# A change to a kernel

A Trainium2 kernel in Tile. Each change is traced through the code before it is run; then its result is given, and at the end why.

## The inputs

From the reference program:

~~~python
D_MODEL = 1024
BATCH = 1
SEQ = 1024
DEPTH = 1
GDN_HEADS = 4
GDN_HEAD_DIM = 128
GDN_WIDTH = GDN_HEADS * GDN_HEAD_DIM
GDN_CONV = 4
GDN_CHUNK = 64
DIL_HEADS = 8
DIL_HEAD_DIM = 64
DIL_WIDTH = DIL_HEADS * DIL_HEAD_DIM
DIL_PATTERNS = ((128, 1), (512, 4), (2048, 16))
BAND_BLOCK = 128
MIX_WIDTH = GDN_WIDTH + DIL_WIDTH
IN_COLS = 3 * GDN_WIDTH + GDN_WIDTH + 2 * GDN_HEADS + 3 * DIL_WIDTH
D_FF = 2816
FFN_CONV = 3
EPS = 1e-6
kernel_name = "hymba_gdn_dilated_convffn"
_drawn_inputs = setup_inputs
def setup_inputs(seed: int = 0) -> dict:
    key = jax.random.key(seed)
    ks = jax.random.split(key, 14)
    f32 = jnp.float32
    x = jax.random.normal(ks[0], (BATCH, SEQ, D_MODEL), f32)
    norm1_w = 1.0 + 0.02 * jax.random.normal(ks[1], (DEPTH, D_MODEL), f32)
    w_in = jax.random.normal(ks[2], (DEPTH, D_MODEL, IN_COLS), f32) * D_MODEL ** -0.5
    conv_qkv_w = jax.random.normal(ks[3], (DEPTH, GDN_CONV, 3 * GDN_WIDTH), f32) * GDN_CONV ** -0.5
    a_log = jnp.log(jax.random.uniform(ks[4], (DEPTH, GDN_HEADS), f32, 1.0, 16.0))
    dt = jnp.exp(jax.random.uniform(ks[5], (DEPTH, GDN_HEADS), f32, math.log(1e-3), math.log(1e-1)))
    dt_bias = dt + jnp.log(-jnp.expm1(-dt))
    gdn_norm_w = 1.0 + 0.02 * jax.random.normal(ks[6], (DEPTH, GDN_HEAD_DIM), f32)
    w_out = jax.random.normal(ks[7], (DEPTH, MIX_WIDTH, D_MODEL), f32) * MIX_WIDTH ** -0.5
    norm2_w = 1.0 + 0.02 * jax.random.normal(ks[8], (DEPTH, D_MODEL), f32)
    w_up = jax.random.normal(ks[9], (DEPTH, D_MODEL, 2 * D_FF), f32) * D_MODEL ** -0.5
    ffn_conv_w = jax.random.normal(ks[10], (DEPTH, FFN_CONV, 2 * D_FF), f32) * FFN_CONV ** -0.5
    w_down = jax.random.normal(ks[11], (DEPTH, D_FF, D_MODEL), f32) * D_FF ** -0.5
    final_norm_w = 1.0 + 0.02 * jax.random.normal(ks[12], (D_MODEL,), f32)
    return {"x": x, "norm1_w": norm1_w, "w_in": w_in, "conv_qkv_w": conv_qkv_w,
            "a_log": a_log, "dt_bias": dt_bias, "gdn_norm_w": gdn_norm_w, "w_out": w_out,
            "norm2_w": norm2_w, "w_up": w_up, "ffn_conv_w": ffn_conv_w, "w_down": w_down,
            "final_norm_w": final_norm_w}
def setup_inputs(seed=0):
    import zlib
    import numpy as np
    out = dict(_drawn_inputs(seed))
    spreads = {}
    factors = {'norm1_w': 3.633, 'gdn_norm_w': 6.476, 'norm2_w': 12.03, 'final_norm_w': 8.342}
    for name, (base, spread) in spreads.items():
        noise = np.random.default_rng([zlib.crc32(name.encode()), seed]).standard_normal(out[name].shape)
        drawn = base * np.exp(spread * noise) if base else spread * noise
        out[name] = __import__('jax').numpy.asarray(drawn.astype(out[name].dtype))
    for name, factor in factors.items():
        out[name] = (out[name] * factor).astype(out[name].dtype)
    return out
~~~

## The kernel

This version passes the check below. Parts that the changes do not touch are left out, as marked.

~~~python
import numpy as np
from contextlib import ExitStack
import concourse.bass as bass
import concourse.tile as tile
from concourse import mybir
F32 = mybir.dt.float32
F32R = mybir.dt.float32r
AF = mybir.ActivationFunctionType
OP = mybir.AluOpType
AX = mybir.AxisListType
PSUM = bass.MemoryType.PSUM
DRAM = bass.MemoryType.DRAM
P = 128
S = 1024
KT = 8
H = 4
NCH = 8
FT = 22
NEG = -1.0e30
APART = 0.5
KSLACK = 1.0
EPS = 1e-6
SLOTS = {"kT": 2, "kU": 2, "dv": 2, "dw": 2, "kt": 4, "uy": 5, "qa": 4, "ev": 2, "go": 2, "Xa": 7, "Xb": 9}
TURNS = {"kT*": ("kT", "kU"), "dv*": ("dv", "dw"), "X": ("Xa",) * 7 + ("Xb",) * 9}
HTAGS = ("kU", "kU", "dw", "dw", "kt", "kt", "kt", "kt", "uy", "uy", "uy", "uy", "uy", "qa", "qa", "qa", "qa",
         "ev", "ev", "go", "go") + ("Xa",) * 7
R1TAGS = ("kU", "kt", "qa", "uy", "kt", "qa", "uy", "ev", "kU", "dw", "uy")
R2TAGS = ("kt", "kt", "uy", "uy", "qa", "qa", "ev", "go", "go", "dw", "Xa")
PTAGS = ("Xb",) * 9 + ("Xa",) * 2
TOKEN = "pe"
SLACK = 3.0
HOP = 0.5
ASLACK = 1.2
MSLACK = 1.5
PSLACK = 0.5
TSLACK = -1.0, -0.6
URGENT = 400
MGAP = 0.6
DENSE = ([("k", 3), ("a", 0, 0), ("a", 0, 1)] + [(c, h) for h in range(4) for c in "qv"] + [("a", 0, 2)]
         + [("a", p, i) for p in (1, 2, 3) for i in range(3)] + [("z", h) for h in range(4)])
class Weave:
    def __init__(self):
        self.pe = 0.0
        self.free = {}
        self.ready = {}
        self.made = {}
        self.used = {}
        self.rings = {}
        self.streams = []
        self.done = set()
    def add(self, level, gen):
        self.streams.append([self.pe, level, len(self.streams), gen])
    def slot(self, tile, tag, bufs):
        ring = self.rings.setdefault(tag, [])
        name = tile.tensor.name
        self.ready[name] = self.used.get(ring[-bufs], 0.0) if len(ring) >= bufs else 0.0
        ring.append(name)
        return tile
    def slot_free(self, tag, bufs):
        ring = self.rings.get(tag, [])
        return self.used.get(ring[-bufs], 0.0) - self.pe if len(ring) >= bufs else 0.0
    def account(self, engine, us, outs, ins, lag):
        names = [a.tensor.name for a in outs + ins]
        free = max(self.free.get(engine, 0.0), self.pe)
        t = max([free] + [d.get(n, 0.0) for n in names for d in (self.ready, self.made)]) + us
        self.free[engine] = free + us
        for n in names:
            self.used[n] = max(self.used.get(n, 0.0), t + lag)
        for a in outs:
            self.ready[a.tensor.name] = t + lag
    def product(self, us, out, *ins):
        names = [a.tensor.name for a in ins] + [out.tensor.name]
        self.pe = max([self.pe] + [self.ready.get(n, 0.0) for n in names]) + us
        for n in names:
            self.used[n] = max(self.used.get(n, 0.0), self.pe + 0.25)
        self.made[out.tensor.name] = self.pe + 0.25
    def need(self, *tiles, slack=0.0):
        return max([0.0] + [self.ready.get(t.tensor.name, 0.0) for t in tiles]) - self.pe + slack
    def until(self, name):
        while name not in self.done:
            yield 0.3
    def run(self):
        idle = 0
        while self.streams:
            ready = [s for s in self.streams if s[0] <= self.pe]
            if not ready:
# ... lines 87 to 98 left out
class Engine:
    def __init__(self, wv, eng, name, fixed, per, lag=0.28, first=None):
        self.args = wv, eng, name, fixed, per, lag, first
    def __getattr__(self, op):
        wv, eng, name, fixed, per, lag, first = self.args
        def call(*a, **kw):
            aps = [x for x in a + tuple(kw.values()) if hasattr(x, "tensor")]
            acc = [kw["accum_out"]] if "accum_out" in kw else []
            n = float(np.prod(aps[0].shape[1:]))
            us = 0.3 + 0.165 * n if kw.get("op") == OP.pow else fixed + per * n
            if "func" not in kw and acc and name == "scalar" and a[2] == AF.Square:
                us += 0.15
            wv.account(name, us, aps[:1] + acc, aps[1:], lag)
            if first is None:
                return getattr(eng, op)(*a, **kw)
            with first(offset=URGENT):
                return getattr(eng, op)(*a, **kw)
        return call
def hybrid_layer(tc, I, out):
    nc = tc.nc
    wv = Weave()
    ve = Engine(wv, nc.vector, "vector", 0.07, 0.00105)
    ac = Engine(wv, nc.scalar, "scalar", 0.12, 0.00085)
    uv = Engine(wv, nc.vector, "vector", 0.07, 0.00105, first=tc.high_priority)
    ua = Engine(wv, nc.scalar, "scalar", 0.12, 0.00085, first=tc.high_priority)
    po_ = Engine(wv, nc.gpsimd, "gpsimd", 0.15, 0.0021)
    sy = Engine(wv, nc.sync, "sync", 0.05, 0.00142, 2.2)
    es = ExitStack()
    cp = es.enter_context(tc.tile_pool(name="cp", bufs=1))
    wp = es.enter_context(tc.tile_pool(name="wp", bufs=1))
    lp = es.enter_context(tc.tile_pool(name="lp", bufs=1))
    sp = es.enter_context(tc.tile_pool(name="sp", bufs=1))
    pp_ = es.enter_context(tc.tile_pool(name="pp", bufs=2, space=PSUM))
    dp = es.enter_context(tc.tile_pool(name="dp", bufs=1, space=DRAM))
    def tile_(pool, shape, dt, name, tag, bufs):
        return wv.slot(pool.tile(list(shape), dt, name=name, tag=tag, bufs=bufs), tag, bufs)
    turns = {}
    def A(name, tag, dt=F32, shape=(P, 1024)):
        if tag in TURNS:
            i = turns[tag] = turns.get(tag, -1) + 1
            tag = TURNS[tag][i % len(TURNS[tag])]
        return tile_(lp, shape, dt, name, tag, SLOTS[tag])
    def X(name, dt=F32R):
        return A(name, "X", dt)
    def const(name, shape, src=None):
        t = cp.tile(list(shape), F32, name=name)
        if src is not None:
            sy.dma_start(t, src)
        return t
    order = mybir.DependencyInfo(mybir.DependencyClass.NoSync, mybir.DependencyReason.DATA)
    def after(inst, anchor, reason="keeps a slot free until it is needed"):
        tc.add_manual_dep(inst.ins, anchor.ins.name, order, reason=reason)
    def mm(dst, lhs, rhs, us, start=True, stop=True, **kw):
        tc.stamp_issue_order_token(nc.tensor.matmul(dst, lhs, rhs, start=start, stop=stop, **kw).ins, TOKEN)
        wv.product(us, dst, lhs, rhs)
    def tp(dst, src):
        tc.stamp_issue_order_token(nc.tensor.transpose(dst, src, ident).ins, TOKEN)
        wv.product(0.11, dst, src)
    def mm3(dst, lhs, rhs, first, last, **kw):
        us = 0.2135 * rhs[0].shape[-1] / 512
        mm(dst, lhs[0], rhs[0], us, first, False, **kw)
        mm(dst, lhs[0], rhs[1], us, False, False, **kw)
        mm(dst, lhs[1], rhs[0], us, False, last, **kw)
    def split(src, hi, lo):
        ac.activation(hi, src, AF.Copy)
        return ve.tensor_tensor(lo, src, hi.bitcast(F32), op=OP.subtract)
    def raw_weight(src, n=1024):
        st = tile_(wp, [P, n], F32, "wst", "wst", 2)
        sy.dma_start(st, src)
        return st
    lows_made = []
    def weight(src, n=1024, st=None):
        if st is None:
            st = raw_weight(src, n)
        hi = tile_(wp, [P, n], F32R, "whi", "whi", 2)
        lo = tile_(wp, [P, n], F32R, "wlo", "wlo", 2)
        lows_made.append(split(st, hi, lo))
        return hi, lo
    def wk(src, st=None):
        return [t.rearrange("p (k m) -> p k m", k=KT) for t in weight(src, st=st)]
    n1 = const("n1", [P, KT], I["n1"])
    mhalf = const("mhalf", [P, NCH])
    ve.memset(mhalf, -0.5)
    phalf = const("phalf", [P, NCH])
    ve.memset(phalf, 0.5)
    def rsqrt(dst, src, n):
        po_.tensor_tensor(dst, src, mhalf[:, :n], op=OP.pow)
    mixer = dp.tile([8, P, S], F32, name="mixer")
    mdram = dp.tile([H, 32, 1024], F32, name="mdram")
    gdram = dp.tile([NCH * H, P], F32, name="gdram")
    xdram = dp.tile([H, 32, 1024], F32, name="xdram")
    xtdram = dp.tile([H, 32, 1024], F32, name="xtdram")
    apark = dp.tile([4, 3, P, S], F32, name="apark")
    qpark = dp.tile([H, P, S], F32, name="qpark")
    atpark = dp.tile([H, P, S], F32, name="atpark")
    xpark = dp.tile([KT, P, S], F32, name="xpark")
    upark = dp.tile([FT, P, S], F32, name="upark")
    def bank(tag, name="ps"):
        return tile_(pp_, (P, 512), F32, name, tag, 2)
    def next_bank(tag, *tiles, slack=0.0):
        while max(wv.need(*tiles), wv.slot_free(tag, 2)) + slack > 1e-3:
            yield max(wv.need(*tiles), wv.slot_free(tag, 2)) + slack
        return bank(tag)
    def half(i):
        return slice(i * 512, i * 512 + 512)
    def v8(t):
        return t.rearrange("p (c t) -> p c t", c=NCH)
# ... lines 206 to 210 left out
    def split_x(xt, k, sl):
        hi, lo = xs[k]
        ac.activation(hi[:, sl], xt[:, sl], AF.Copy, scale=n1[:, k:k + 1])
        ve.scalar_tensor_tensor(lo[:, sl], xt[:, sl], n1[:, k:k + 1], hi[:, sl].bitcast(F32), op0=OP.mult,
                                op1=OP.subtract)
    def squares(k):
        sqs[k] = A("sq", "qa")
        ac.activation(sqs[k], xts[k], AF.Square)
        if k == 1:
            ve.tensor_tensor(acc, sqs[0], sqs[1], op=OP.add)
        elif k > 1:
            inst = ve.tensor_tensor(acc, acc, sqs[k], op=OP.add)
            if k == 6:
                after(inst, first_lo, "the products wait for these weights")
    sqs = {}
    for k in range(KT):
        xt = A("xt", ("kT*", "dv*")[k % 2])
        xts.append(xt)
        if k % 2 == 0:
            wst = tile_(wp, [P, 2, 384], F32, "wst", "wst", 2)
            whi, wlo = [A(nm, "uy", F32R, (P, 2, 384)) if k < 4 else A(nm, "kt", F32R, (P, 2, 384))
                        for nm in ("whi", "wlo")]
            wk0.append((whi, wlo))
        xs.append((X("xhi"), X("xlo")))
        if k == 0:
            sy.dma_start(wst[:, 0, :], I["w0"][0, :, 0])
# ... lines 237 to 243 left out
        else:
            if k % 2 == 0:
                sy.dma_start(wst, I["w0"][k // 2])
            parts = [half(0), half(1)] if k == 1 else [slice(0, S)]
            for sl in parts:
                sy.dma_start(xt[:, sl], I["xT"][k * P:(k + 1) * P, sl])
# ... lines 250 to 256 left out
    squares(KT - 1)
    ident = const("ident", [P, P], I["ident"])
    ones = const("ones", [P, 8])
    ve.memset(ones, 1.0)
# ... lines 261 to 264 left out
    gnw = const("gnw", [P, 1], I["gnw"])
    alog = const("alog", [P, H], bass.AP(tensor=I["a_log"].tensor, offset=I["a_log"].offset, ap=[[0, P], [1, H]]))
    dtb = const("dtb", [P, H], bass.AP(tensor=I["dt_bias"].tensor, offset=I["dt_bias"].offset, ap=[[0, P], [1, H]]))
    gw2 = const("gw2", [P, 1])
    ve.tensor_scalar(gw2, gnw, 0.5, None, op0=OP.mult)
    wba = tile_(sp, [P, KT, 32], F32, "wba", "t1", 1)
    po_.memset(wba, 0.0)
    sy.dma_start(wba[:, :, :8], I["wba"])
    ve.tensor_tensor(wba[:, :, :8], wba[:, :, :8], n1[:, :, None].to_broadcast([P, KT, 8]), op=OP.mult)
    barow = A("barow", "go")
    wbank = bank("atr", "warm")
    for _ in range(13):
        mm(wbank[:, :P], warm, warm, 0.3)
    pst = [bank(t) for t in ("hf", "asc", "ch") for _ in range(2)]
    def first():
        for k in range(KT):
            w = wk0[k // 2]
            for i in range(6) if k > 1 else (0, 2, 4, 1, 3, 5):
                yield wv.need(*xs[k], *w)
                m, h = divmod(i, 2)
                wm = [t[:, k % 2, m * P:(m + 1) * P] for t in w]
                mm3(pst[i], wm, [t[:, half(h)] for t in xs[k]], k == 0, k == KT - 1)
        wv.done.add("first")
    rst = const("rst", [P, NCH])
    rstdB = const("rstdB", [P, S])
    def norms():
        yield wv.need(acc, slack=8.0)
        ssp = yield from next_bank("atr", acc)
        for c in range(NCH):
            mm(ssp[:, c:c + 1], acc[:, c * P:(c + 1) * P], ones[:, :1], 0.215)
# ... lines 295 to 300 left out
        for h in range(2):
            if h:
                yield wv.need(rstdB, slack=0.3)
            pb = yield from next_bank("atr")
            for c in range(4):
                i = 4 * h + c
                tp(pb[:, c * P:(c + 1) * P], rst[:, i:i + 1].to_broadcast([P, P]))
            ve.tensor_copy(rstdB[:, half(h)], pb)
        wv.done.add("norms")
    beta = sp.tile([P, NCH, H], F32, name="beta")
    gc = sp.tile([P, NCH, H], F32, name="gc")
    ngam = sp.tile([P, NCH, H], F32, name="ngam")
    ngc = sp.tile([P, NCH, H], F32, name="ngc")
    def gates():
# ... lines 315 to 322 left out
        yield wv.need(barow, slack=2.0)
        pt = yield from next_bank("atr", barow)
# ... lines 325 to 329 left out
        ba = sp.tile([P, NCH, 8], F32, name="ba")
# ... lines 331 to 335 left out
        zt = sp.tile([P, NCH, H], F32, name="zt")
        ve.tensor_tensor(zt, ba[:, :, H:], dtb[:, None, :].to_broadcast([P, NCH, H]), op=OP.add)
        az = sp.tile([P, NCH, H], F32, name="az")
# ... lines 339 to 342 left out
        ea = sp.tile([P, H], F32, name="ea")
        ac.activation(ea, alog, AF.Exp)
        g = sp.tile([P, NCH, H], F32, name="g")
        ve.scalar_tensor_tensor(g, az, -1.0, ea[:, None, :].to_broadcast([P, NCH, H]), op0=OP.mult,
                                       op1=OP.mult)
        pt = yield from next_bank("atr", g)
# ... lines 349 to 358 left out
        wv.done.add("gates")
    def scaled(pair, name, by_class=False, tag="ev", t=None, hs=(0, 1)):
        if t is None:
            t = A(name, tag)
        for h in hs:
            sl = half(h)
            if by_class:
                ve.tensor_tensor(t[:, sl].rearrange("p (n c u) -> p n u c", n=4, c=4),
                                        pair[h].rearrange("p (n u c) -> p n u c", n=4, c=4),
                                        rstdB[:, sl].rearrange("p (n u c) -> p n u c", n=4, c=4), op=OP.mult)
            else:
                ve.tensor_tensor(t[:, sl], pair[h], rstdB[:, sl], op=OP.mult)
        return t
# ... lines 372 to 375 left out
        ac.activation(y, xr, AF.Copy, scale=gcw[:, j, 3:4])
# ... lines 377 to 384 left out
        th = ac.activation(xr, y, AF.Tanh, scale=0.5)
        klast.append(ve.scalar_tensor_tensor(y, xr, 1.0, y, op0=OP.add, op1=OP.mult))
        kends[j - 4] = th, klast[-1]
        return y
    put_off = []
    def gate(og, xr, anchor=None):
        y = A("zz", "ev")
        insts = [ac.activation(y, xr, AF.Tanh, scale=0.5),
                 ve.scalar_tensor_tensor(y, y, 1.0, xr, op0=OP.add, op1=OP.mult),
                 ve.tensor_tensor(og, og, y, op=OP.mult)]
        last["og"] = insts[2:]
        if anchor is not None:
            after(insts[0], anchor[0], "the softmax goes first")
            after(insts[1], anchor[1], "the softmax goes first")
    def small(name, bufs=2):
        return tile_(sp, (P, NCH), F32, name, name, bufs)
    G = [dict() for _ in range(H)]
    T = {}
    gated = {}
    def first_keys():
        xr = [scaled(pst[2 * h:2 * h + 2], "xr", tag=("ev", "ev", "qa")[h]) for h in range(3)]
        for h in range(3):
            T["k", h] = conv_silu(xr[h], 4 + h, "kT", "kT*")
            wv.add(3, kprep(h))
            yield wv.need(T["k", h])
    def dense():
# ... lines 411 to 457 left out
        wv.done.add("dense")
    def tokens(src, dst, scale=None, ss=None):
        for hh in range(2):
            pt = yield from next_bank("atr", src)
# ... lines 462 to 477 left out
        kT = T["k", h]
# ... lines 479 to 483 left out
        rows = gdram.rearrange("(c h) t -> h c t", h=H)[h]
# ... lines 485 to 497 left out
        yield wv.need(kT, slack=SLACK + 1.5 * (h == 0))
# ... lines 499 to 522 left out
        d.update(kT=kT, dec=dec, ge=ge, nk=nk, bp=bp, ke=ke, um=um)
# ... lines 524 to 529 left out
        yield wv.need(qT, slack=SLACK)
# ... lines 531 to 535 left out
        at = A("at", "qa", shape=(P, NCH, P))
# ... lines 537 to 551 left out
    def vprep(h, vT):
        yield from wv.until(("q", h))
        yield wv.need(vT, slack=SLACK)
        G[h]["vtok"] = yield from tokens(vT, A("vtok", ("dv", "dw")[h % 2]), G[h]["nk"])
        wv.done.add(("v", h))
# ... lines 557 to 580 left out
    def apart():
        while wv.pe < mlast[0] + MGAP:
            yield mlast[0] + MGAP - wv.pe
    def merge(pair, anchor):
        tag = ("asc", "ch")[pair]
        yield wv.need(xdram)
# ... lines 587 to 616 left out
        yield wv.need(y1p, w1, slack=MSLACK)
# ... lines 618 to 630 left out
        lo, up = slice(0, 64), slice(64, 128)
# ... lines 632 to 659 left out
    def chain_load(h, s):
        t = A("qat", "go" if s == 1 and h < 2 else "qa", shape=(P, 2, 512))
        sy.dma_start(t[:, 0, :], qpark[h][:, half(s)])
        sy.dma_start(t[:, 1, :], atpark[h][:, half(s)])
        return t
    ct = []
    def chain(h):
# ... lines 667 to 670 left out
        kT, ktok, vtok, yt, ge, rq, gq, ke = [d[n] for n in ("kT", "ktok", "vtok", "yt", "ge", "rq", "gq", "ke")]
        if not ct:
            ct.append(A("ct", "uy", shape=(P, 8, P)))
        sts = ct[0][:, 2 * h:2 * h + 2, :]
        qa = chain_load(h, 0)
        ps = bank(("asc", "ch")[h // 2])
        ms = small("ms", 4)
        tg = str(h)
        st = None
        for c in range(NCH):
            cs = slice(c * P, (c + 1) * P)
            if c == 2 and h < 2:
                qb = chain_load(h, 1)
            if c == 3 and h >= 2:
                yield from wv.until(("c", h - 2, 3))
                qb = chain_load(h, 1)
            if c == 4:
                qa = qb
            qT, at = [qa[:, i, (c % 4) * P:(c % 4 + 1) * P] for i in range(2)]
            if c == 0:
                r = vtok[:, cs]
                yield wv.need(ps, vtok, yt)
            else:
                yield wv.need(ps, st, slack=HOP)
                mm(ps[:, 0:P], kT[:, cs], st, 0.215)
                r = tile_(sp, [P, P], F32, "r", "r" + tg, 1)
                uv.scalar_tensor_tensor(r, ps[:, 0:P], ngam[:, c, h:h + 1], vtok[:, cs], op0=OP.mult, op1=OP.add)
                yield wv.need(r, slack=HOP)
            mm(ps[:, P:2 * P], yt[:, c, :], r, 0.215)
            w = tile_(sp, [P, P], F32, "w", "w" + tg, 1)
            if c < NCH - 1:
                wke = tile_(sp, [P, P], F32, "wke", "r" + tg, 1)
                uv.tensor_scalar(wke, ps[:, P:2 * P], ke[:, c:c + 1], None, op0=OP.mult)
            ua.activation(w, ps[:, P:2 * P], AF.Copy)
            if c < NCH - 1:
                yield wv.need(wke, slack=HOP)
                mm(ps[:, 2 * P:3 * P], ktok[:, cs], wke, 0.215)
                sn = sts[:, c % 2, :]
                if c == 0:
                    uv.tensor_copy(sn, ps[:, 2 * P:3 * P])
                else:
                    uv.scalar_tensor_tensor(sn, st, ge[:, c:c + 1], ps[:, 2 * P:3 * P], op0=OP.mult, op1=OP.add)
            yield wv.need(w, qa, slack=HOP)
            po = yield from next_bank("atr")
            if c:
                mm(po[:, P:2 * P], qT, st, 0.215)
            mm(po[:, :P], at, w, 0.215)
            ua.activation(vtok[:, cs], po[:, :P], AF.Copy, scale=rq[:, c:c + 1])
            if c:
                uv.scalar_tensor_tensor(vtok[:, cs], po[:, P:2 * P], gq[:, c:c + 1], vtok[:, cs], op0=OP.mult,
                                        op1=OP.add)
            if c < NCH - 1:
                st = sn
            osq = tile_(sp, [P, P], F32, "osq", "osq", 1)
            ua.activation(osq, vtok[:, cs], AF.Square, accum_out=ms[:, c:c + 1])
            wv.done.add(("c", h, c))
        uv.tensor_scalar(ms, ms, 1.0 / 128, EPS, op0=OP.mult, op1=OP.add)
        rsqrt(ms, ms, NCH)
        po_.tensor_tensor(v8(vtok), v8(vtok), ms[:, :, None].to_broadcast([P, NCH, P]), op=OP.mult)
        wv.add(1, finish(h, vtok))
    def finish(h, osb):
        for hh in range(2):
            pt = yield from next_bank("atr", osb, slack=0.8)
            for c in range(4):
                i = 4 * hh + c
                tp(pt[:, c * P:(c + 1) * P], osb[:, i * P:(i + 1) * P])
            ot = tile_(sp, [P, 512], F32, "ot", "t2", 2)
            ac.activation(ot, pt, AF.Copy, scale=gw2)
            sy.dma_start(mixer[h][:, half(hh)], ot)
        wv.done.add(("o", h))
    def by_block(t):
        return t.rearrange("p (n c u) -> p n c u", n=NCH, c=4)
    def att_load(pi):
        qT, kT, vT = [A(nm, "uy") for nm in ("qT", "kT", "vT")]
        for i, t in ((2, vT), (0, qT), (1, kT)):
            sy.dma_start(t, apark[pi, i])
        return qT, kT, vT
    def att_values(vT):
        vn, vc = A("vn", "kt"), A("vc", "kt")
        for hh in range(2):
            pt = yield from next_bank("atr", vT, slack=ASLACK * (hh == 0))
            for c in range(4):
                i = 4 * hh + c
                tp(pt[:, c * P:(c + 1) * P], vT[:, i * P:(i + 1) * P])
            ac.activation(vn[:, half(hh)], pt, AF.Copy)
        queue = wv.free["sync"]
        for c in range(4):
            for n in range(4):
                sy.dma_start(vc[32 * n:32 * n + 32].rearrange("u (c b d) -> u c b d", c=4, b=2)[:, c],
                             vn[32 * c:32 * c + 32].rearrange("u (b n d) -> u n b d", b=2, n=4)[:, n])
        wv.ready[vc.tensor.name] = max(wv.pe, wv.ready[vn.tensor.name]) + 6.0
        wv.free["sync"] = max(wv.pe, queue) + 1.6
        return vn, vc
    HALVES = (slice(0, 64), slice(64, 128))
    CBLOCKS = (0, 0, 1, 1, 1, 1, 2, 2)
    def attention():
# ... lines 767 to 776 left out
        def mask(n):
            i, o, step, w, m = ((0, 128, 128, 128, 1), (0, 0, 256, 256, 1), (0, 0, 128, 128, 3), (0, 384, 128, 128, 3),
                                (1, 0, 128, 128, 3), (1, 384, 192, 128, 3), (1, 0, 736, 256, 2), (1, 0, 704, 256, 2))[n]
            t = mks[i]
            return bass.AP(tensor=t.tensor, offset=t.offset + o, ap=[t.ap[0], [step, m], [1, w]]), m
        def scores(pair):
            for it, tag in zip(pair, ("asc", "atr")):
                it["k0"] = max(it["n"] - 1, 0) * P
                it["n1"] = (it["n"] + 1) * P - it["k0"]
                it["wd"] = it["n1"] + P * it["nb"]
                it["ps"] = [bank(tag) for _ in range(2)]
            yield wv.need(*pair[0]["ps"], *pair[1]["ps"], pair[0]["q"], pair[0]["k"])
            for it in pair:
                n, k0, n1_ = it["n"], it["k0"], it["n1"]
                for e, er in enumerate(HALVES):
                    mm(it["ps"][e][:, :n1_], it["q"][er, n * P:(n + 1) * P], it["k"][er, k0:k0 + n1_], 0.00085 * n1_)
            for it in pair:
                n, n1_, wd = it["n"], it["n1"], it["wd"]
                for c in range(4 if it["nb"] else 0):
                    o = slice(32 * c, 32 * c + 32)
                    for e, er in enumerate(HALVES):
                        mm(it["ps"][e][o, n1_:wd].rearrange("p (n u) -> p n u", u=32),
                           it["q"][er, n * P + 32 * c:n * P + 32 * c + 32], by_block(it["k"])[er, :4 * it["nb"], c, :],
                           0.00022 * (wd - n1_), tile_position=(64 * e, 32 * c))
                ends = softmax(it)
            while put_off:
                gate(*put_off.pop(0), ends)
        def softmax(it):
            pss, wd = it.pop("ps"), it["wd"]
            sm = it["sm"] = A("sm", "dv*", shape=(P, 2, 512))
            mx = tile_(sp, [P, 4], F32, "mx", "mx", 4)
            mn, den = mx[:, :2], mx[:, 2:]
            mv, m = mask(it["n"])
            return normalise(pss, wd, sm, mn, den, mv, m)
        def normalise(pss, wd, sm, mn, den, mv, m):
            for e in range(2):
                uv.tensor_tensor_reduce(out=sm[:, e, :wd].rearrange("p (a b) -> p a b", a=m),
                                        in0=pss[e][:, :wd].rearrange("p (a b) -> p a b", a=m), in1=mv, scale=-0.125,
                                        scalar=-NEG, op0=OP.add, op1=OP.min, accum_out=mn[:, e:e + 1])
            for e in range(2):
                exp = ua.activation(sm[:, e, :wd], sm[:, e, :wd], AF.Exp, bias=mn[:, e:e + 1], scale=-1.0,
                                    accum_out=den[:, e:e + 1])
            uv.reciprocal(den, den)
            for e in range(2):
                div = uv.tensor_scalar(sm[:, e, :wd], sm[:, e, :wd], den[:, e:e + 1], None, op0=OP.mult)
            return exp, div
        def turned(it, e, pt, pp):
            wd, n1_ = it["wd"], it["n1"]
            inst = uv.tensor_copy(pt[:, :n1_], pp[:, :n1_])
            if it["g"]["pi"] == 3 and it["n"] == 7 and e == 1:
                lows = last.get("wlo", [])
                last["probabilities"] = inst
                for lo in lows:
                    after(lo, inst, "the probabilities go first")
                for slow in last["og"] + last.get("olo", [])[1:]:
                    after(slow, (lows or [inst])[0], "the first weights go first")
            if it["nb"]:
                ua.activation(it["pb"][e][:, it["u"], :it["nb"]].rearrange("p b t -> p (b t)"), pp[:, n1_:wd], AF.Copy)
        def turn(pair):
            pts = A("pt", "dv*", shape=(P, 4, 256))
            for b, (it, tag) in enumerate(zip(pair, ("asc", "atr"))):
                sm, wd, n1_ = it["sm"], it["wd"], it["n1"]
                it["pt"] = []
                for e in range(2):
                    pt = pts[:, 2 * b + e, :]
                    it["pt"].append(pt)
                    pp = bank(tag)
                    yield wv.need(pp, sm, slack=TSLACK[b])
                    for i in range(wd // P):
                        tp(pp[:, i * P:(i + 1) * P], sm[:, e, i * P:(i + 1) * P])
                    turned(it, e, pt, pp)
        def values(pair):
            yield wv.need(pair[0]["po"], *pair[0]["pt"], slack=-PSLACK)
            for it in pair:
                u = it["u"]
                for i in range(it["n1"] // P):
                    for e, er in enumerate(HALVES):
                        mm(it["po"][er, u * P:(u + 1) * P], v8(it["vn"])[:, it["k0"] // P + i, er],
                           it["pt"][e][:, i * P:(i + 1) * P], 0.11, u == 0 and i == 0, False, skip_group_check=True)
        def merge_classes(g):
            vcv = g["vc"].rearrange("p (c b d) -> p c b d", c=4, b=2)
            po, nb = g["po"], g["nb"]
            yield wv.need(*g["pb"], slack=-PSLACK)
            for c in range(4):
                for b in range(nb):
                    us = slice(2 if b == nb - 1 else 0, 4)
                    for e in range(2):
                        er = slice(64 * e, 64 * e + 64)
                        mm(po[er].rearrange("p (u t) -> p u t", u=4)[:, us, 32 * c:32 * c + 32],
                           vcv[:, c, b, er], g["pb"][e][:, us, b, 32 * c:32 * c + 32], 0.14 if us.start == 0 else 0.08,
                           False, c == 3 and b == nb - 1, skip_group_check=True)
        def give(g):
            po, hh = g["po"], g["hh"]
            oT = tile_(sp, [P, 512], F32, "oT", "t2", 2)
            ve.tensor_copy(oT.rearrange("p (n u c) -> p n c u", n=4, c=4),
                           po.rearrange("p (n c u) -> p n c u", n=4, c=4))
            if g["pi"] < 3 or hh == 0:
                sy.dma_start(mixer[4 + g["pi"]][:, half(hh)], oT)
            else:
                last["oT"] = oT
            if hh == 1:
                wv.done.add(("o", 4 + g["pi"]))
        pipe = []
        def advance(pair, more=None):
            done = pipe.pop() if pipe else None
            if done is not None:
                yield from turn(done)
            if more is not None:
                last["values"] = yield from more
            if pair is not None:
                yield from scores(pair)
                pipe.append(pair)
            if done is not None:
                yield from values(done)
                if done[1]["u"] == 3:
                    yield from merge_classes(done[0]["g"])
                    give(done[0]["g"])
        for pi in range(4):
            q, k, vn, vc = cur
            for hh in range(2):
                nb = 1 + hh
                if hh == 1 and pi < 3:
                    yield from wv.until(("a", pi + 1, 2))
                    qkv = att_load(pi + 1)
                po = bank("ch")
                pb = [A("pb", "qa", shape=(P, 4, nb, P)) for _ in range(2)]
                if pi == 3 and hh == 1:
                    wv.done.add("last group")
                g = dict(po=po, pb=pb, nb=nb, hh=hh, pi=pi, vc=vc)
                for u in (0, 2):
                    more = att_values(qkv[2]) if (hh, u) == (1, 2) and pi < 3 else None
                    yield from advance([dict(n=4 * hh + i, u=i, q=q, k=k, vn=vn, nb=CBLOCKS[4 * hh + i], po=po, pb=pb, g=g)
                                        for i in (u, u + 1)], more)
            if pi < 3:
                cur = qkv[:2] + last["values"]
        yield from advance(None)
        wv.done.add("attention")
    ots = {}
    last = {}
    x1 = {}
    MORDER = (0, 4, 1, 5, 2, 6, 3, 7)
    def load_residual(m):
        x1[m] = A("x1", "kT")
        sy.dma_start(x1[m], I["xT"][m * P:(m + 1) * P, :])
    def mixer_splits():
        yield from wv.until("dense")
        load_residual(MORDER[0])
        load_residual(MORDER[1])
        wv.done.add("residual")
        for i in range(8):
            yield from wv.until(("o", i))
            ots[i] = (X("ohi"), X("olo"))
            if i < H:
                lo = split(gated[i], *ots[i])
                last.setdefault("olo", []).append(lo)
                if i and "probabilities" in last:
                    after(lo, last["probabilities"], "the probabilities go first")
            else:
                src = A("ot", "ev")
                for h in range(2):
                    sl = half(h)
                    if i < 7 or h == 0:
                        sy.dma_start(src[:, sl], mixer[i][:, sl])
                    split(src[:, sl] if i < 7 or h == 0 else last["oT"], *[t[:, sl] for t in ots[i]])
            yield wv.need(*ots[i])
            wv.done.add(("ot", i))
    fcw = tile_(sp, (P, 2 * FT, 3), F32, "fcw", "fcw", 1)
    sy.dma_start(fcw, I["fcw"])
    n2 = const("n2", [P, KT], I["n2"])
    fw = const("fw", [P, KT], I["fw"])
    def out_proj():
        yield from wv.until("dense")
        ws = [wk(I["wo"][m]) for m in MORDER[:2]]
        last["wlo"] = lows_made[-2:]
        yield from wv.until("last group")
        yield from wv.until("residual")
        pts, third = {}, []
        todo = [(k, j) for k in range(8) for j in range(2)]
        while todo:
            now = [a for a in todo if ("ot", a[0]) in wv.done and (a[1] == 0 or "attention" in wv.done)]
            if not now:
                yield 0.3
                continue
            k, j = now[0]
            todo.remove(now[0])
            m, w = MORDER[j], ws[j]
            if k == H and not third:
                third.extend(A(nm, "qa", F32R) for nm in ("whi", "wlo"))
                split(raw_weight(I["wo"][MORDER[2]]), *third)
            if m not in pts:
                pts[m] = [bank(("hf", "ch")[j]) for _ in range(2)]
            for h in range(2):
                yield wv.need(pts[m][h], *w, *ots[k])
                mm3(pts[m][h], [t[:, k, :] for t in w], [t[:, half(h)] for t in ots[k]], k == 0, k == 7)
        for j, m in enumerate(MORDER):
            w = ws.pop(0)
            for h in range(2):
                if j > 1:
                    pt = bank("hf")
                    yield wv.need(pt, *w)
                    for k in range(8):
                        mm3(pt, [t[:, k, :] for t in w], [t[:, half(h)] for t in ots[k]], k == 0, k == 7)
                        yield 0.0
                else:
                    pt = pts[m][h]
                ve.tensor_tensor(x1[m][:, half(h)], x1[m][:, half(h)], pt, op=OP.add)
            if j + 2 < 8:
                ws.append(wk(I["wo"][MORDER[j + 2]]) if j else
                          [t.rearrange("p (k m) -> p k m", k=KT) for t in third])
                load_residual(MORDER[j + 2])
            elif j == 6:
                up_first()
                wv.done.add("last weights")
            residual(m)
        wv.done.add("proj")
    hb = {}
    B = {n: [None] * 4 for n in ("B11", "B21", "B22", "T1", "T2", "T3", "T4")}
    hcount = [0]
    def block(name, tag):
        t = A(name, tag, F32R, (P, 2, 512))
        return t[:, 0, :], t[:, 1, :]
    def hblock(name, i):
        b = B[name][i] = block(name, HTAGS[hcount[0]])
        hcount[0] += 1
        return b
    def split_block(b, src):
        last["hi"] = ac.activation(b[0], src, AF.Copy)
        return ve.tensor_tensor(b[1], src, b[0].bitcast(F32), op=OP.subtract)
    def residual(m):
        sy.dma_start(xpark[m], x1[m])
        t = hb[m] = A("hb", "dv")
        for h in range(2):
            ac.activation(t[:, half(h)], x1[m][:, half(h)], AF.Copy, scale=n2[:, m:m + 1])
        i = m % 4
        if m < 4:
# ... lines 1012 to 1015 left out
        else:
# ... lines 1017 to 1025 left out
            split_block(hblock("B22", i), b22)
            last["lasts"].append(last["hi"])
        for h in range(2):
            sl = half(h)
# ... lines 1030 to 1033 left out
    def rms2_power():
        ps = bank("atr")
        for c in range(NCH):
            mm(ps[:, c:c + 1], rstdB[:, c * P:(c + 1) * P], ones[:, :1], 0.215)
        rs = sp.tile([P, NCH], F32, name="rs")
        uv.tensor_scalar(rs, ps[:, :NCH], 1.0 / 1024, EPS, op0=OP.mult, op1=OP.add)
        rsqrt(rs, rs, NCH)
        return rs
    def rms2_spread(rs):
        for h in range(2):
            pb = bank("atr")
            for c in range(4):
                tp(pb[:, c * P:(c + 1) * P], rs[:, 4 * h + c:4 * h + c + 1].to_broadcast([P, P]))
            ve.tensor_copy(rstdB[:, half(h)], pb)
    W = {}
    raws = {}
    def load_up(n):
        raws[n] = []
        for gu in range(2):
            t = tile_(wp, [P, 1024], F32, "wst", "wst" if gu == 0 or n == 0 else "whi", 2)
            sy.dma_start(t, I["wu"][n, gu])
            raws[n].append(t)
    def up_weights(n, names):
        g, u = raws[n]
# ... lines 1058 to 1071 left out
        if "A22" in names:
# ... lines 1073 to 1075 left out
            split_block(w["S2"], u0)
            pairs = [[A("pair", "Xb", F32R) for _ in range(2)] for _ in range(2)]
            split_block(pairs[0], g)
            ve.tensor_tensor(u0, g1, u0, op=OP.subtract)
            split_block(pairs[1], u)
            if n == 1:
                after(last["hi"], last["u3"], "the next product waits for the copy")
            for i, name in enumerate(("S3", "A12", "S4", "A22")):
                w[name] = [t[:, half(i % 2)] for t in pairs[i // 2]]
    def up_first():
        load_up(0)
        up_weights(0, ("A11", "S1"))
    PRODUCTS = {"P1": ("A11", "B11"), "P2": ("A12", "B21"), "P3": ("S4", "B22"), "P4": ("A22", "T4"),
                "P5": ("S1", "T1"), "P6": ("S2", "T2"), "P7": ("S3", "T3")}
    def up_product(n, name, pt, first=True, last=True, ks=range(4)):
        wn, hn = PRODUCTS[name]
        w = W[n][wn]
        for k in ks:
            yield wv.need(pt, w[0], w[1], *B[hn][k][:2])
            mm3(pt, [t[:, k * P:(k + 1) * P] for t in w[:2]], B[hn][k][:2], first and k == 0, last and k == 3,
                skip_group_check=True)
    def up(n, before):
        xg, xu = A("xg", "kT"), A("xu", "kT")
        pa = bank("asc", "pa")
        yield from up_product(n, "P1", pa, True, False)
        p1 = tile_(sp, [P, 512], F32, "p1", "t2", 2)
        ac.activation(p1, pa, AF.Copy)
        if before is not None:
            yield from before()
        pc = bank("ch", "pc")
        if before is None:
            yield from up_product(n, "P5", pc, True, False)
            pd = bank("hf", "pd")
            yield from up_product(n, "P2", pd, ks=range(3))
        yield from up_product(n, "P6", pa, False, False)
        u2 = tile_(wp, [P, 512], F32, "u2", "wlo", 2)
        inst = ac.activation(u2, pa, AF.Copy)
        if before is None:
            for hi in last["lasts"]:
                after(hi, inst, "the next product waits for the copy")
        if before is None:
            yield from up_product(n, "P2", pd, False, ks=(3,))
            rs = rms2_power()
        else:
            yield from up_product(n, "P5", pc, True, False)
        yield from up_product(n, "P7", pa, False, False)
        if before is None:
# ... lines 1123 to 1132 left out
        def rest():
            yield from up_product(n, "P3", pc, False)
            ve.tensor_tensor(xg[:, half(1)], u2, pc, op=OP.add)
            del W[n]
            up_tail(n, xg, xu)
# ... lines 1138 to 1155 left out
    UORDER = ("A11", "S1", "S2", "S3", "A12", "S4", "A22")
# ... lines 1157 to 1171 left out
    HT = FT // 2
# ... lines 1173 to 1176 left out
    LAST = 5
    LATE = 6
    def raw_tile(name, tag, src, n=2):
        t = tile_(wp, [P, n, 512], F32, name, tag, 2)
        sy.dma_start(t, src)
        return t
    def wd_rows(j, mg):
        v = I["wd"].rearrange("(e j p) c -> j p e c", e=2, p=P)
        return v[j, :, :, mg * 512:mg * 512 + 512]
    def acts(name, tag, j, hh):
        t = A(name, tag, shape=(P, 2, 512))
        sy.dma_start(t, upark.rearrange("(e j) p t -> j p e t", e=2)[j, :, :, half(hh)])
        return t
    prev = {}
    def keep(name, inst):
        if name in prev:
            after(inst, prev[name], "in the order written down")
        prev[name] = inst
    def dv(out_, a, b, op):
        keep("vector", ve.tensor_tensor(out_, a, b, op=op))
    def sc(out_, a, func=AF.Copy):
        keep("scalar", ac.activation(out_, a, func))
    def pr_tile(tag=None):
        if tag is None:
            tag = PTAGS[pcount[0] % len(PTAGS)]
            pcount[0] += 1
        return A("pr", tag, F32R, (P, 2, 512))
    def pair_tiles():
        return pr_tile(), pr_tile()
    def one_tile(tag=None):
        t = pr_tile(tag)
        return t[:, 0, :], t[:, 1, :]
    def lows(b, src):
        dv(b[1], src, b[0].bitcast(F32), OP.subtract)
    def blocks(pair):
        hi, lo = pair
        return [(hi[:, i, :], lo[:, i, :]) for i in range(2)]
# ... lines 1214 to 1216 left out
            g = raw_tile("wd", ("wst", "whi")[j % 2], wd_rows(j, 0))
# ... lines 1218 to 1226 left out
            def sums():
                dv(r[:, 0, :], q[:, 0, :], r[:, 0, :], OP.subtract)
                dv(q[:, 0, :], q[:, 1, :], q[:, 0, :], OP.subtract)
                if j >= LATE:
                    dv(r[:, 1, :], r[:, 1, :], q[:, 1, :], OP.subtract)
                    dv(r[:, 1, :], r[:, 1, :], r[:, 0, :], OP.add)
            later.append(sums)
        elif stage == 1:
            u = raw_tile("wd", "wst", wd_rows(j, 1))
# ... lines 1236 to 1254 left out
            g = raw_tile("wd", "wst", wd_rows(j, 0))
            u = raw_tile("wd", "whi", wd_rows(j, 1))
# ... lines 1257 to 1274 left out
    SUMS = {(0, 3): (0,), (0, 4): (1,), (0, 5): (2, 3), (0, 6): (4, 5), (1, 0): (10,)}
    def other(jobs, step):
        for j in SUMS.get(step, (step[1] - 1,) if step[0] == 0 and step[1] > 6 else ()):
            later[j]()
        for job, *a in jobs:
            job(*a)
    def take_x1(mg):
        for m in range(4 * mg, 4 * mg + 4):
            x1h[m] = A("x1h", ("kT", "kT", "dv", "dv", "Xa", "Xa", "Xa", "Xa")[m])
    def load_x1(mg, hh):
        for m in range(4 * mg, 4 * mg + 4):
            sy.dma_start(x1h[m][:, half(hh)], xpark[m][:, half(hh)])
    res = {}
    def load_res(mg, hh, i):
        m = 4 * mg + i
        t = res[m, hh] = tile_(wp, [P, 2, 512], F32, "res", "wlo", 2)
        sy.dma_start(t, xpark[m:m + 2].rearrange("e p t -> p e t")[:, :, half(hh)])
    def add_res(m, hh):
        x = x1h[m][:, half(hh)]
        dv(x, x, res[m - m % 2, hh][:, m % 2, :], OP.add)
    def add_half(m):
        x = x1h[m][:, half(0)]
        dv(x, x, x1h[4 + m][:, half(0)], OP.add)
    def down(pd, i, op, sl, first, last_):
        (whi, wlo), (hhi, hlo) = op
        c = slice(i * P, (i + 1) * P)
        mm3(pd[:, sl], (whi[:, c], wlo[:, c]), (hhi[:, sl], hlo[:, sl]), first, last_, skip_group_check=True)
    def part(m, hh, sl):
        return slice(512 * hh + sl.start, 512 * hh + sl.stop)
    def copy_to(pd, m, hh):
        sc(x1h[m][:, half(hh)], pd)
    def add_to(pd, m, hh, sl):
        x = x1h[m][:, part(m, hh, sl)]
        return ve.tensor_tensor(x, x, pd[:, sl], op=OP.add)
# ... lines 1309 to 1313 left out
        inst = ac.activation(rstdB[:, sp_] if start else sq[:, sl], x, AF.Square)
# ... lines 1315 to 1333 left out
        inst = ve.tensor_scalar(rs[:, :n_], ss[:, :n_], 1.0 / 1024, EPS, op0=OP.mult, op1=OP.add)
# ... lines 1335 to 1341 left out
        pb = bank(tags[1])
# ... lines 1343 to 1350 left out
    def square(m, hh=0):
        complete(m, hh, slice(0, 512), turn=True)
    STEPS = [(s_, j) for s_ in range(4) for j in range(HT)]
    ADDS = (((0, 0), (1, 0)), ((0, 1), (1, 1)), ((1, 1), (0, 1)))
    JOBS = {6: [(take_x1, 0)], 8: [(take_x1, 1)], 12: [(load_res, 0, 0, 0)], 13: [(load_res, 0, 0, 2)],
# ... lines 1356 to 1366 left out
        pb = [bank(t, "dw") for t in ("hf", "ch") for _ in range(2)]
# ... lines 1368 to 1388 left out
        for inst in outs:
            after(inst, prev["vector"], "the last steps' weights go first")
        adds = {}
        def last_product(i, sl, alone=False):
            for j in range(HT - LAST, HT):
                down(pa[i], i, ops[3, j][0], sl, False, j == HT - 1)
            adds[i, sl.start] = add_to(pa[i], 4 + i, 0, sl)
            return complete(4 + i, 0, sl, alone)
# ... lines 1397 to 1423 left out
    def tile_of(c):
        return w[:, c:c + 128].reshape(8, 128, 128).transpose(1, 0, 2).reshape(128, 1024)
# ... lines 1426 to 1433 left out
    def logs(mult):
        return np.where(mult > 0, 8.0 * np.log(np.maximum(mult, 1)), NEG)
# ... lines 1436 to 1463 left out
def kernel(**inputs):
    import concourse.bacc as bacc
    from concourse.bass_utils import run_bass_kernel_spmd
    arrays = host_inputs(inputs)
    nc = bacc.Bacc("TRN2", target_bir_lowering=False, num_devices=1)
    I = {n: nc.dram_tensor(f"in_{n}", a.shape, mybir.dt.from_np(a.dtype), kind="ExternalInput").ap()
         for n, a in arrays.items()}
    out = nc.dram_tensor("out_xT", (1024, S), F32, kind="ExternalOutput").ap()
    with tile.TileContext(nc, schedule_with_timeline_sim=True) as tc:
        hybrid_layer(tc, I, out)
    r = run_bass_kernel_spmd(nc, [{f"in_{n}": a for n, a in arrays.items()}], core_ids=[0])
    return np.ascontiguousarray(r.results[0]["out_xT"].T).reshape(1, S, 1024)
~~~

## The check

Each version is built for the chip and then run in the instruction-level simulator with its race detector on. The run must end, and the outputs must be finite and agree with the reference within bounds. A version can fail by a data race, a semaphore race, a deadlock, NaN or inf, wrong values, a read of memory that it has not written, or a refusal by the build. The simulator fills memory that was never written with NaN and refuses most reads of bytes that still belong to an earlier tile. Tile gives a tile its slot at its first write; tiles of one tag take their slots in the order in which the code first writes them, while other ready work may be reordered; a deadlock over slots is found when the kernel is built.

## Change 1, to the kernel above

~~~diff
--- before.py
+++ after.py
@@ -154,6 +154,9 @@
     def tp(dst, src):
         tc.stamp_issue_order_token(nc.tensor.transpose(dst, src, ident).ins, TOKEN)
         wv.product(0.11, dst, src)
+    def tp_half(dst, src, rows):
+        tc.stamp_issue_order_token(nc.tensor.transpose(dst, src[rows], ident[rows, rows]).ins, TOKEN)
+        wv.product(0.035, dst, src)
     def mm3(dst, lhs, rhs, first, last, **kw):
         us = 0.2135 * rhs[0].shape[-1] / 512
         mm(dst, lhs[0], rhs[0], us, first, False, **kw)
@@ -820,31 +823,39 @@
             for e in range(2):
                 div = uv.tensor_scalar(sm[:, e, :wd], sm[:, e, :wd], den[:, e:e + 1], None, op0=OP.mult)
             return exp, div
-        def turned(it, e, pt, pp):
-            wd, n1_ = it["wd"], it["n1"]
-            inst = uv.tensor_copy(pt[:, :n1_], pp[:, :n1_])
-            if it["g"]["pi"] == 3 and it["n"] == 7 and e == 1:
+        def turned(it, h, pts, b, pp):
+            nl = it["n1"] // P
+            th = slice(64 * h, 64 * h + 64)
+            inst = uv.tensor_copy(pts[:, 2 * b:2 * b + 2, :it["n1"]].rearrange("p e (i t) -> p e i t", t=P)[:, :, :, th],
+                                  pp[:, :, :nl, :])
+            if it["g"]["pi"] == 3 and it["n"] == 7 and h == 1:
                 lows = last.get("wlo", [])
                 last["probabilities"] = inst
-                for lo in lows:
+                for lo in [] if "products" in last else lows:
                     after(lo, inst, "the probabilities go first")
-                for slow in last["og"] + last.get("olo", [])[1:]:
+                for slow in [] if "products" in last else last["og"] + last.get("olo", [])[1:]:
                     after(slow, (lows or [inst])[0], "the first weights go first")
-            if it["nb"]:
-                ua.activation(it["pb"][e][:, it["u"], :it["nb"]].rearrange("p b t -> p (b t)"), pp[:, n1_:wd], AF.Copy)
+            for i in range(it["nb"]):
+                ua.activation(it["pb"][i][:, it["u"], :, th], pp[:, :, nl + i, :], AF.Copy)
         def turn(pair):
+            def wait():
+                return max(wv.need(pair[0]["sm"], pair[1]["sm"]), *[wv.slot_free(t, n) for t in ("asc", "atr")
+                                                                    for n in (1, 2)]) + TSLACK[1]
+            while wait() > 1e-3:
+                yield wait()
             pts = A("pt", "dv*", shape=(P, 4, 256))
+            banks = []
             for b, (it, tag) in enumerate(zip(pair, ("asc", "atr"))):
-                sm, wd, n1_ = it["sm"], it["wd"], it["n1"]
-                it["pt"] = []
+                it["pt"] = [pts[:, 2 * b + e, :] for e in range(2)]
+                nt = it["wd"] // P
+                banks.append([bank(tag)[:, :2 * nt * 64].rearrange("p (e i t) -> p e i t", e=2, t=64) for _ in range(2)])
+            for b, it in enumerate(pair):
                 for e in range(2):
-                    pt = pts[:, 2 * b + e, :]
-                    it["pt"].append(pt)
-                    pp = bank(tag)
-                    yield wv.need(pp, sm, slack=TSLACK[b])
-                    for i in range(wd // P):
-                        tp(pp[:, i * P:(i + 1) * P], sm[:, e, i * P:(i + 1) * P])
-                    turned(it, e, pt, pp)
+                    for i in range(it["wd"] // P):
+                        for pp, rows in zip(banks[b], HALVES):
+                            tp_half(pp[:, e, i, :], it["sm"][:, e, i * P:(i + 1) * P], rows)
+                for h in range(2):
+                    turned(it, h, pts, b, banks[b][h])
         def values(pair):
             yield wv.need(pair[0]["po"], *pair[0]["pt"], slack=-PSLACK)
             for it in pair:
@@ -863,7 +874,7 @@
                     for e in range(2):
                         er = slice(64 * e, 64 * e + 64)
                         mm(po[er].rearrange("p (u t) -> p u t", u=4)[:, us, 32 * c:32 * c + 32],
-                           vcv[:, c, b, er], g["pb"][e][:, us, b, 32 * c:32 * c + 32], 0.14 if us.start == 0 else 0.08,
+                           vcv[:, c, b, er], g["pb"][b][:, us, e, 32 * c:32 * c + 32], 0.14 if us.start == 0 else 0.08,
                            False, c == 3 and b == nb - 1, skip_group_check=True)
         def give(g):
             po, hh = g["po"], g["hh"]
@@ -899,7 +910,7 @@
                     yield from wv.until(("a", pi + 1, 2))
                     qkv = att_load(pi + 1)
                 po = bank("ch")
-                pb = [A("pb", "qa", shape=(P, 4, nb, P)) for _ in range(2)]
+                pb = [A("pb", "qa", shape=(P, 4, 2, P)) for _ in range(nb)]
                 if pi == 3 and hh == 1:
                     wv.done.add("last group")
                 g = dict(po=po, pb=pb, nb=nb, hh=hh, pi=pi, vc=vc)
@@ -960,6 +971,7 @@
             k, j = now[0]
             todo.remove(now[0])
             m, w = MORDER[j], ws[j]
+            last["products"] = True
             if k == H and not third:
                 third.extend(A(nm, "qa", F32R) for nm in ("whi", "wlo"))
                 split(raw_weight(I["wo"][MORDER[2]]), *third)
~~~

### Trace

**Step 1. The hunks.**
- `tp_half`: a PE transpose of 64 partitions, `src[rows]` against `ident[rows, rows]`; `rows` is 0:64 or 64:128.
- `turned`: indexed by token half `h` instead of head `e`; one VectorE copy into `pts` for both heads; one ScalarE copy per class block into `pb[i]`; the `after` edges are dropped once `"products" in last`.
- `turn`: one wait loop; four banks taken at once (two "asc", two "atr"), viewed `p e i t`; transposes alternate between the two banks of an item.
- `merge_classes`: reads `pb[b][:, us, e, ...]`.
- `pb`: `nb` tiles of shape (P, 4, 2, P), tag "qa".
- `out_proj`: sets `last["products"]`.

**Step 2. Do the views fit a bank?** `wd = n1 + 128*nb`, `nt = wd // 128`, view width `2*nt*64`.
- n=0: n1=128, nb=0, nt=1, 128 columns.
- n=1: n1=256, nt=2, 256 columns.
- n=2..5: nb=1, nt=3, 384 columns.
- n=6, 7: nb=2, nt=4, 512 columns, exactly one bank.

All stay within (P, 512) fp32.

**Step 3. Transpose operands.** The source `sm[:, e, i*128:(i+1)*128][rows]` is 64 tokens by 128 keys; the result is 128 keys by 64 tokens, the shape of `pp[:, e, i, :]`. `ident[64:128, 64:128]` is a 64×64 identity starting on partition 64, as the source does. The Trainium skill, "TensorE: Matmul & The Clock Gate", says both operands' start partition gives the row tile, at 0, 32, 64 or 96; 0 and 64 qualify. Source is fp32 SBUF, output fp32 PSUM. `softmax` wrote `sm[:, e, :wd]` on all 128 partitions.

**Step 4. Row tiles against banks.** The Trainium skill, "PSUM — Partial Sum Buffer", warns that two row tiles must not write one bank at once. `zip(banks[b], HALVES)` pairs bank 0 with rows 0:64 and bank 1 with rows 64:128 for every `e`, `i`. Each bank sees one row tile during its tile's life. When a slot passes on, the new tile's first write waits on the release of the old one, after its evacuation. The same page says a group's first matmul clears written-bits, not data; no transpose here accumulates, so up to eight blocks share a bank safely.

**Step 5. Two engines reading one bank.** `uv.tensor_copy` and `ua.activation` both read `pp`. Tile orders two engines on one bank inside a tile, and each `pp` is a view of one tile.

**Step 6. Coverage of `pts`.** Destination for n=1: (128, 2, 2, 64) after `[:, :, :, th]`; source `pp[:, :, :2, :]` is the same. h=0 fills columns 0:64 and 128:192 of rows `2b`, `2b+1`; h=1 fills 64:128 and 192:256. For n=0, nl=1: columns 0:128, and `values` reads `range(128 // P)`, only i=0. Element [key, e, i*128 + 64h + t] is the probability of token 64h+t, the old layout. Each operand has three free dimensions, which fit an access pattern.

**Step 7. Coverage of `pb`.** `merge_classes` uses `us = slice(2 if b == nb - 1 else 0, 4)`.
- hh=0, nb=1: reads `pb[0]` at u=2, 3. Items n=2, 3 have `CBLOCKS` 1 and write `pb[0][:, u, :, th]` for both h.
- hh=1, nb=2: b=0 reads u=0..3, written by n=4..7 (i=0). b=1 reads u=2, 3, written by n=6, 7 (i=1) from `pp[:, :, 3, :]`, below nt=4.

Shapes are (128, 2, 64) on both sides, with `e` in the dimension the matmul indexes. No unwritten byte is read. Size is 1024 floats, the slot size.

**Step 8. First-write order on "qa".** `pb[1]` of hh=1 is now first written at n=6, two pairs after `pb[0]`. Other streams may write "qa" tiles between. Slots come at first write, so this shortens the hold. Attention takes three "qa" tiles per `pi` instead of four, never more than two per group. In the last group, `third` (two "qa" tiles) could be written before `pb[1]`; it is made at `k == H`. Then `pb[0]`, `pb[1]` and `third` make four of four slots, and step 11 shows the earlier holders' readers precede.

**Step 9. Slots of "asc" and "atr".** Both tags have two slots, and `turn` takes both. It has no `yield` between `bank(tag)` and the last `turned`, so no other stream writes a tile inside that stretch. The question is whether another stream holds a bank with PE work still unissued. `finish`, `att_values` and `chain`'s `po` issue all matmuls without a yield after `next_bank`. `chain`'s `ps` and `merge` hold "asc" across yields; their start relative to attention is in lines left out. The old `turn` and `scores` also took both "asc" tiles per pair, so peak demand is the same. In `scores`, banks are taken, then `yield wv.need(...)`; that is unchanged and writes fix the order.

Within `turn`: item 0's transposes need the slots of `scores(pair)`, released by the `tensor_tensor_reduce` issued earlier. Item 1's need "atr" likewise. No cycle forms.

**Step 10. Does `wait()` end?** `slot_free(t, n)` reads `used` of the newest two ring entries, all accounted already, so it is finite and falls as `wv.pe` advances. `run` is left out; `next_bank` uses the same loop form. `TSLACK[1]` is -0.6. `pts` under "dv*" is taken after the wait, in the same turn order.

**Step 11. The manual edges.** `after(lo, inst)` makes the first `wlo` splits wait for the last probability copy (pi=3, n=7, h=1). A cycle needs `inst`'s transposes behind a matmul that needs `lo`. `out_proj` products need `ws`. If one was issued first, `last["products"]` is set and both loops are empty. If none was issued, every product follows the transposes in PE token order. The tested key is written by `last["products"] = True` before the first `mm3`. `mixer_splits` adds edges only to later `lo` instructions, pointing at an instruction already issued. Could `inst` depend on `last["og"]` or `olo` by a slot? It needs `pts`, `sm` ("dv"/"dw") and banks, whose earlier holders are attention tiles. `last["og"]` is set in `gate`, as before.

**Step 12. Shifted timing.** The cost 0.035 and the new waits change the interleaving of streams, and so the order of shared tags ("ev", "qa"). Streams are gated by `wv.until` names, and Tile derives data waits from the traced order. A slot deadlock from a new interleaving is possible; the printed lines show none.

**Step 13. Forecast.** No certain fault was found. Possible ones, ranked: a build-time deadlock from the changed interleaving; a refusal of the 64-row transpose; a bank conflict. The riskiest new access is the pair of row-tiled transposes, closed by `for pp, rows in zip(banks[b], HALVES)`. The version should pass.

Verdict before the run: it passes the check (chance of passing: 70 in 100).

### Result

The version passed the check. It also gave the right result on a Trainium2 chip.

## Why change 1 passed

A near version deadlocked:

~~~text
DeadlockException: Deadlock detected!
Tile wst_5116 (needed by I-5117, InstDMACopy from kernel.py::113) is waiting for a slot of tag 'wst' (without tag= or offset=, a tile's tag is its name) of pool 'wp' (bufs=2); all of that tag's slots are held by wst_4831, wst_4837.
Tile x1_4825 (needed by I-4826, InstDMACopy from kernel.py::113) is waiting for a slot of tag 'kT' of pool 'lp' (bufs=2); all of that tag's slots are held by og_4639, x1_4823.
Tile ot_5107 (needed by I-5108, InstDMACopy from kernel.py::113) is waiting for a slot of tag 'ev' of pool 'lp' (bufs=2); all of that tag's slots are held by ot_4984, zz_4819.
[cut]
~~~

From that version to this one:

~~~diff
--- before.py
+++ after.py
@@ -832,7 +832,7 @@
                 lows = last.get("wlo", [])
                 last["probabilities"] = inst
-                for lo in lows:
+                for lo in [] if "products" in last else lows:
                     after(lo, inst, "the probabilities go first")
-                for slow in last["og"] + last.get("olo", [])[1:]:
+                for slow in [] if "products" in last else last["og"] + last.get("olo", [])[1:]:
                     after(slow, (lows or [inst])[0], "the first weights go first")
             for i in range(it["nb"]):
@@ -972,4 +972,5 @@
             todo.remove(now[0])
             m, w = MORDER[j], ws[j]
+            last["products"] = True
             if k == H and not third:
                 third.extend(A(nm, "qa", F32R) for nm in ("whi", "wlo"))
~~~

The riskiest place was the pair of `after` loops in `turned` at pi=3, n=7, h=1. They put the first `wlo` splits behind the last probability copy `inst`, and `last["og"]` and the later `olo` splits behind the first of those. `out_proj` may issue products once "last group" is set, before that copy, and `mm`, `tp` and `tp_half` stamp each of their PE instructions with `TOKEN`. A product issued first needs `wlo`; `wlo` waits for `inst`; `inst` needs transposes ordered behind the product. That is a cycle. `last["products"] = True`, set before the first `mm3` of `out_proj`, empties both loops through `[] if "products" in last`.

The rule comes from the code: a manual edge must not delay an instruction that an already issued product needs, when the anchor's producers are ordered behind that product in the fixed PE order.

The near version lacks the guard, and its message fits. Tag 'wst' is held by wst_4831 and wst_4837, likely the two raw `wo` tiles awaiting their low split. `zz_4819` ('ev') likely awaits the delayed multiply in `gate`, and `og_4639` ('kT') a delayed `olo` split. The message names slots, not the edge. That deadlock arises in the build, so nothing reaches a chip.

The kernel before the change has the unguarded loops; likely its interleaving issued the copy before the first product (order not run).

The row tiles stay in separate banks through `zip(banks[b], HALVES)`, as the Trainium skill, "PSUM — Partial Sum Buffer", requires.

The trace in hindsight. Step 11 decided it: it named the cycle and the guard that closes it, and the near version deadlocks without that guard.

Step 8 is false twice. "two pairs after `pb[0]`": `pb[0]` is first written at n=4 (pair 4, 5) and `pb[1]` at n=6 (pair 6, 7), one pair later. "step 11 shows the earlier holders' readers precede": step 11 does not treat "qa".

Steps 9 and 10 rested on left-out lines (the start of `chain` and `merge`, `run`); step 11's "earlier holders are attention tiles" was a guess, since `vtok` and `finish` share those tags. The result settles step 12's doubt about slots and step 13's about the 64-row transpose; the chip run also gave the right result.

To carry over. When a change shifts the interleaving of traced streams, retest each manual `after` edge: check whether a consumer of the delayed instruction can now be issued ahead of the anchor's producers in the fixed PE order, and find the line that drops the edge in that case.
